# A change to a kernel

A Trainium2 kernel in raw Bass. Each change is traced through the code before it is run; then its result is given, and at the end why.

## The inputs

From the reference program:

~~~python
D_MODEL = 1024
BATCH = 1
SEQ = 512
DEPTH = 2
DEC_BATCH = 8
DEC_SEQ = 1
PAST_LEN = 256
PAGE_SIZE = 128
N_PAGES = PAST_LEN // PAGE_SIZE
HEAD_DIM = 64
W_A = D_MODEL // 2
W_B = D_MODEL - W_A
H_A = W_A // HEAD_DIM
H_B = W_B // HEAD_DIM
H_IDX = 4
D_IDX = 64
TOPK_MAX = 256
D_FF = 4 * D_MODEL
ROPE_THETA = 10000.0
EPS = 1e-6
Q_BLOCK = 128
RET_CHUNK = 128
COL_SIZES = (W_A, W_A, W_A, H_IDX * D_IDX, D_IDX, H_IDX, W_B, W_B, W_B, W_B)
N_IN = sum(COL_SIZES)
kernel_name = "hymba_dsa_retention_decoder_step"
F32 = jnp.float32
_drawn_inputs = setup_inputs
def setup_inputs(seed: int = 0) -> dict:
    key = jax.random.key(seed)
    ks = jax.random.split(key, 20)
    used = DEC_BATCH * N_PAGES
    n_pool = used + max(1, used // 4)
    nrm = jax.random.normal
    def gain(k, shape):
        return 1.0 + 0.05 * nrm(k, shape, F32)
    page_table = jax.random.permutation(ks[0], n_pool)[:used].reshape(DEC_BATCH, N_PAGES).astype(jnp.int32)
    return {
        "x_prompt": nrm(ks[1], (BATCH, SEQ, D_MODEL), F32),
        "x_sample": nrm(ks[2], (DEC_BATCH, DEC_SEQ, D_MODEL), F32),
        "cache_k": nrm(ks[3], (DEPTH, n_pool, PAGE_SIZE, H_A, HEAD_DIM), F32),
        "cache_v": nrm(ks[4], (DEPTH, n_pool, PAGE_SIZE, H_A, HEAD_DIM), F32),
        "cache_kidx": nrm(ks[5], (DEPTH, n_pool, PAGE_SIZE, D_IDX), F32),
        "state_ret": nrm(ks[6], (DEPTH, DEC_BATCH, H_B, HEAD_DIM, HEAD_DIM), F32),
        "page_table": page_table,
        "w_in": nrm(ks[7], (DEPTH, D_MODEL, N_IN), F32) * D_MODEL ** -0.5,
        "w_out": nrm(ks[8], (DEPTH, D_MODEL, D_MODEL), F32) * D_MODEL ** -0.5,
        "g_ret": gain(ks[9], (DEPTH, W_B)),
        "g_mix_pre": gain(ks[10], (DEPTH, D_MODEL)),
        "g_mix_post": gain(ks[11], (DEPTH, D_MODEL)),
        "g_ffn_pre": gain(ks[12], (DEPTH, D_MODEL)),
        "g_ffn_post": gain(ks[13], (DEPTH, D_MODEL)),
        "w_up": nrm(ks[14], (DEPTH, D_MODEL, D_FF), F32) * D_MODEL ** -0.5,
        "w_down": nrm(ks[15], (DEPTH, D_FF, D_MODEL), F32) * D_FF ** -0.5,
    }
def setup_inputs(seed=0):
    import zlib
    import numpy as np
    out = dict(_drawn_inputs(seed))
    spreads = {}
    factors = {}
    for name, (base, spread) in spreads.items():
        noise = np.random.default_rng([zlib.crc32(name.encode()), seed]).standard_normal(out[name].shape)
        drawn = base * np.exp(spread * noise) if base else spread * noise
        out[name] = __import__('jax').numpy.asarray(drawn.astype(out[name].dtype))
    for name, factor in factors.items():
        out[name] = (out[name] * factor).astype(out[name].dtype)
    return out
~~~

## The kernel

This version passes the check below. Parts that the changes do not touch are left out, as marked.

~~~python
import numpy as np
import concourse.bass as bass
from concourse import mybir
from contextlib import ExitStack
F32 = mybir.dt.float32
I32 = mybir.dt.int32
ALU = mybir.AluOpType
ACT = mybir.ActivationFunctionType
AX_X = mybir.AxisListType.X
D = 1024
DEPTH = 2
SEQ = 512
# ... lines 13 to 18 left out
NH = 8
NI = 4
FF = 4 * D
P = 128
# ... lines 23 to 26 left out
NT = SEQ // P
# ... lines 28 to 30 left out
W = 512
# ... lines 32 to 44 left out
P_SLOTS = 4
# ... lines 46 to 48 left out
MARK = -3e38
ATT_SCALE = HD ** -0.5
# ... lines 51 to 136 left out
PER_LAYER = dict(
    proj_done=40, tok_mm=2, tr_mm=19, ts_mm=3, dot_mm=12, sdot_mm=1, wm_mm=1, ssc_mm=1, cache_used=16,
    vrep_mm=1, spt_mm=1, att_mm=32, pt_mm=32, pv_mm=32, as_mm=1, ra_mm=8, su_mm=4, o_mm=4, bt_mm=5, mt_done=16,
    stat_mm=6, st_mm=168, tok_std=6, proj_read=40, tr_read=19, ts_read=3, dot_read=12, srelu_done=1,
    wm_ready=1, sp_exp=2, vrep_ready=2, spt_ready=1, p_exp=32, pt_ready=32, as_read=1, blk_read=4, gate_exp=5,
    gstd_ready=5, bt_read=5, sq_ready=64, wo_read=16, std_ready=6, h_ready=32, p1_ready=24, c11_act=20, f11_ready=16,
    f22_ready=16, f21_ready=16, f12_ready=16, rtok_ready=2, rope_done=25, wx_ready=1, comb_done=12, bias_ready=3,
    ssc_read=1, sbias_ready=1, smx_ready=2, sp_ready=2, om_ready=2, att_read=32, p_ready=32, gate_ready=5,
    kbd_ready=4, attm_ready=8, sbd_ready=4, qtd_ready=3, o_read=5, gvar_ready=5, b_ready=5, sret_ready=1, sopart=1,
    rstd_ready=6, x_ready=32, hn_ready=16, ht_ready=16, u2_ready=24, u3_ready=24, c22_ready=24, c21_ready=24,
    c12_ready=24, ft_ready=64, c11_dve=4, dn_ready=16, knew_done=8, gain_ready=5, osq_ready=5,
    pads_ready=2, sq_used=54, s_ready=96, kidx_in=256, gains_in=32, state_in=16, out_ki=32, out_k=32, out_v=32,
    out_r=48, bounce=64, bounce_o=16, w_slot0=208, w_slot1=208, w_slot2=224, w_slot3=224, c_slot0=128, c_slot1=128,
    c_slot2=128, c_slot3=128)
def item_bank(n):
    return n % 2
def square_first(norm, h, k):
    return [s for s in SQUARES if s[0:2] == (norm, h)][0] == (norm, h, k)
def square_direct(norm, h, k):
    return (norm, h) == (4, 1) and k in (4, 6)
def squares_of(layer):
    return [s for s in SQUARES if s[0] < 5 or layer < DEPTH - 1]
def square_number(layer, norm, h, k):
    order = squares_of(layer)
    n = order.index((norm, h, k)) + 1
    return n, sum(1 for s in order[0:n] if not square_first(*s) and not square_direct(*s))
def counter():
    n = {}
    def up(sem):
        n[sem.num] = n.get(sem.num, 0) + 1
        return n[sem.num]
    return n, up
def build(nc, x, w_idx, w_all, gains, g_first, g_ret, cache_k, cache_v, cache_ki, state, pages, tab_cos, tab_sin,
          dmask, k_decay, q_decay, c_decay, s_gamma, ident, expand, select, diag, causal, sum_parts,
          y, k_out, v_out, ki_out, ret_out, ks_out, vs_out, kis_out, rets_out):
    ctx = ExitStack()
    with ctx:
        def sb(name, shape, dt=F32):
            return ctx.enter_context(nc.sbuf_tensor(name, shape, dt))
        x_feat = sb("x_feat", [P, KD, TOK])
        h_feat = sb("h_feat", [P, KD, TOK])
        mix = sb("mix", [P, KD, TOK])
        wring = [sb(f"wring{i}", [P, UNIT]) for i in range(SLOTS)]
        BIG = 4 * TILES * W + 3 * 4 * SEQ
        FFT, SUM_AT, SUM_SET = (KD + FT) * TOK, BIG + 2368, 1024
        arena = sb("arena", [P, BIG + CSLOTS * 4 * L + 3 * W + 256 + 384 + 512])
        big = arena[:, 0:BIG]
        osb = big[:, 0:KD * TOK].rearrange("p (j n) -> p j n", n=TOK)
        ff = big[:, KD * TOK:(FT + KD) * TOK].rearrange("p (j n) -> p j n", n=TOK)
        TW = 2 * WIDE + SEQ // 2
        def sums_of(a, at, n):
            v = a[:, at:at + n * TW].rearrange("p (j n) -> p j n", n=TW)
            return v[:, :, 0:WIDE], v[:, :, WIDE:2 * WIDE], v[:, :, 2 * WIDE:TW]
        ft2, ft3, ft4 = sums_of(arena, FFT, FT // 2)
        at = [0]
        def part(size, **kw):
            at[0] += size
            return big[:, at[0] - size:at[0]].rearrange("p (t n) -> p t n", **kw)
        kT = part(4 * SEQ, n=SEQ)
        zr = [part(TILES * W, n=W) for _ in range(2)]
        v_tok = part(TILES * W, n=W)
        gate = part(TILES * W, n=W)
        qT = part(4 * SEQ, n=SEQ)
        kbd = part(NT * W, n=W)
        mix_flat = mix.rearrange("p j n -> p (j n)")
        ht2, ht3, ht4 = sums_of(mix_flat, 0, KD // 2)
        p1_more = sb("p1_more", [P, EARLY - P1_SLOTS, WIDE])
        p1_more_flat = p1_more.rearrange("p i n -> p (i n)")
        qiT = kbd[:, 0:2, :]
        kdup = sb("kdup", [P, NT, P])
        wi = sb("wi", [P, TILES, NI])
        causal_bias = sb("causal_bias", [P, P])
        CACHE = CSLOTS * 4 * L
        sel_bias = arena[:, BIG + CACHE + 3 * W:BIG + CACHE + 3 * W + 256 + 384 + 512]
        masks = [causal_bias[:, 0:P], sel_bias[:, 0:256], sel_bias[:, 256:640], sel_bias[:, 640:1152]]
        top8 = sb("top8", [P, 8])
        s_sbw = [sb(f"s_sb{i}", [P, TOK]) for i in range(2)]
        s_sb = [a[:, 0:W] for a in s_sbw]
        p_sbw = [sb(f"p_sb{i}", [P, TOK]) for i in range(2)]
        p_sb = [a[:, 0:W] for a in p_sbw] + [p1_more_flat[:, i * W:(i + 1) * W] for i in range(P_SLOTS - 2)]
        pt_sbw = [sb("pt_sb0", [P, TOK]), sb("pt_sb1", [P, 2 * WIDE])]
        pt_sb = [a[:, 0:W] for a in pt_sbw]
        temps = arena[:, BIG + CACHE:BIG + CACHE + 3 * W]
        sqr = [pt_sbw[1][:, i * WIDE:(i + 1) * WIDE] for i in range(2)]
        attm = temps[:, 0:NH * P].rearrange("p (h n) -> p h n", n=P)
        qTd = temps[:, NH * P:NH * P + 4 * P].rearrange("p (h n) -> p h n", n=P)
        raw = [temps[:, i * W:(i + 1) * W] for i in range(3)]
        rt = p_sb
# ... lines 225 to 231 stand in the diff
        u2s = [std[:, 0:WIDE], p_sbw[1][:, 0:WIDE]]
        u3s = [upd[:, 0:WIDE], rstd_ffn[:, 0:WIDE]]
        p1s = sb("p1s", [P, P1_SLOTS, WIDE])
        p1_flat = p1s.rearrange("p i n -> p (i n)")
        rope_tmp = osq = rstd_ffn[:, 0:W]
        std_tok = sb("std_tok", [P, TILES])
        rtok = sb("rtok", [P, 3, TILES])
        gate_flat = gate.rearrange("p t n -> p (t n)")
        kit = gate_flat[0:HD, 0:NB * L].rearrange("p (b k) -> p b k", k=L)
        qis = sb("qis", [HD, NB, 32])
        wx = sb("wx", [NB, 2, P]); wm = sb("wm", [P, 2, NB])
        rs = p1_flat[:, 0:2 * L].rearrange("p (g k) -> p g k", k=L)
        works = p1_flat[0:NB, 2 * L:3 * L]; bias_s = p1_flat[0:NB, 3 * L:4 * L]
        tops = sb("tops", [NB, 8])
        qs = sb("qs", [P, NB, P]); kTs = sb("kTs", [P, 4, NB])
        caches = arena[:, BIG:BIG + CACHE]
        cring = [caches[:, i * 4 * L:(i + 1) * 4 * L] for i in range(CSLOTS)]
        st = caches[:, 0:2048]
        ps_s = rs
        mxs = sb("mxs", [P, 2]); nms = sb("nms", [P, 2]); sms = sb("sms", [P, 2]); ris = sb("ris", [P, 2])
        vrep = gate[:, 0:2, :]
        pts = gate[:, 2, :].rearrange("p (i n) -> p i n", n=P)
        qr = sb("qr", [P, 32]); kr = sb("kr", [P, 32]); vr = sb("vr", [P, HD])
        op = sb("op", [P, HD]); op2 = caches[0:NB, 2048:3072].rearrange("p (h j e) -> p h j e", h=NH, j=2); o_s = s_sb[1][0:NB]
        gcol = sb("gcol", [P, 4, KD]); gfirst = sb("gfirst", [P, KD]); gret = sb("gret", [P, W])
        cosT = sb("cosT", [P, TILES, HD]); sinT = sb("sinT", [P, TILES, HD])
        dm = sb("dm", [P, NH, P]); kdec = sb("kdec", [P, NH]); qdec = sb("qdec", [P, 4, P])
        cdec = sb("cdec", [P, 4]); gam = sb("gam", [P, 1])
        idn = sb("idn", [P, P]); exps = sb("exps", [NB, 2, P]); sel = sb("sel", [P, 2, NB])
        dg = sb("dg", [P, NH]); ones = sb("ones", [P, P]); eps = sb("eps", [P, 1])
        pg = sb("pg", [1, NB * NPAGES], I32)
        ps = ctx.enter_context(nc.psum_tensor("ps", [P, 8, 512], F32))
        per_layer = {}
        def sem(name):
            s = ctx.enter_context(nc.semaphore(name))
            if name in PER_LAYER:
                per_layer[s.num] = PER_LAYER[name]
            return s
        const_in = sem("const_in"); tabs_in = sem("tabs_in"); zeroed = sem("zeroed"); y_out = sem("y_out")
        x_in = [sem(f"x_in{i}") for i in range(len(X_CUTS) - 1)]
        gfirst_in = sem("gfirst_in")
        first_w = [sem(f"first_w{i}") for i in range(len(W_CUTS) - 1)]
        pages_in = sem("pages_in")
        first_sq = sem("first_sq")
        first_sum = sem("first_sum")
        first_h = sem("first_h")
        gains_in = sem("gains_in")
        next_w = [sem(f"next_w{i}") for i in range(2)]
        kidx_in = sem("kidx_in")
        state_in = sem("state_in")
        last_upd = sem("last_upd")
        y_mm = sem("y_mm")
        y_read = sem("y_read")
        sq_ready = sem("sq_ready")
        sq_used = sem("sq_used")
        stat_mm = sem("stat_mm")
        std_ready = sem("std_ready")
        rstd_ready = sem("rstd_ready")
        tok_mm = sem("tok_mm")
        tok_std = sem("tok_std")
        rtok_ready = sem("rtok_ready")
        h_ready = sem("h_ready")
        proj_done = sem("proj_done")
        proj_read = sem("proj_read")
        rope_done = sem("rope_done")
        tr_mm = sem("tr_mm")
        tr_read = sem("tr_read")
        ts_mm = sem("ts_mm")
        ts_read = sem("ts_read")
        dot_mm = sem("dot_mm")
        dot_read = sem("dot_read")
        comb_done = sem("comb_done")
        sdot_mm = sem("sdot_mm")
        srelu_done = sem("srelu_done")
        wx_ready = sem("wx_ready")
        wm_mm = sem("wm_mm")
        wm_ready = sem("wm_ready")
        ssc_mm = sem("ssc_mm")
# ... lines 310 to 324 left out
        att_mm = sem("att_mm")
        att_read = sem("att_read")
        p_exp = sem("p_exp")
# ... lines 328 to 380 left out
        dve_step = sem("dve_step")
# ... lines 382 to 401 left out
        def past(s):
            return now[0] * per_layer.get(s.num, 0)
# ... lines 404 to 512 left out
        def _(pe):
# ... lines 514 to 679 left out
            def attend(i):
# ... lines 681 to 695 left out
                if i < NT * NH and i % 2 == 0:
# ... lines 697 to 699 left out
                    else:
                        pe.wait_ge(att_read, past(att_read) + i)
                    for e in range(2):
                        rr = slice(e * HD, (e + 1) * HD)
                        mm(ps[:, 4 + e, 0:(b + 1) * P], qT[rr, h // 2, b * P:(b + 1) * P], kT[rr, h // 2, 0:(b + 1) * P],
                           start=True, stop=True).then_inc(att_mm, 1)
                if 3 <= i < NT * NH + 3:
# ... lines 707 to 712 left out
                    for m in range(j // NH + 1):
                        last = nc.tensor.transpose(ps[:, 2 + j % 2, m * P:(m + 1) * P], p_sb[j % P_SLOTS][:, m * P:(m + 1) * P], idn[:])
# ... lines 715 to 802 left out
            def beside_vb(i, k):
                if i == 0 and k % 2:
                    if k == 1:
                        pe.wait_ge(rope_done, past(rope_done) + 5 * TILES)
                        pe.wait_ge(att_read, past(att_read) + NT * NH)
# ... lines 808 to 942 left out
        def _(act):
# ... lines 944 to 948 left out
            for k in range(KD):
                act.wait_ge(x_in[cut_of(X_CUTS, k)], 16)
                nc.scalar.activation(h_feat[:, k, :], x_feat[:, k, :], ACT.Copy, scale=gfirst[:, k:k + 1]).then_inc(first_h, 1)
# ... lines 952 to 986 left out
                act.wait_ge(tok_mm, past(tok_mm) + h + 1)
                if h == 0:
                    nc.scalar.activation(std_tok[:, 0:2], ps[:, 6, 0:2], ACT.Sqrt, bias=eps[:]).then_inc(tok_std, 1)
                else:
                    nc.scalar.activation(std_tok[:, 2:NT], ps[:, 7, 2:NT], ACT.Sqrt, bias=eps[:]).then_inc(tok_std, 1)
                    for q4 in range(0, P, 32):
                        rr = slice(q4, q4 + NB)
                        nc.scalar.activation(std_tok[rr, NT:TILES], ps[rr, 7, NT:TILES], ACT.Sqrt, bias=eps[rr]).then_inc(tok_std, 1)
            def next_input(h, k):
                act.wait_ge(x_ready, past(x_ready) + (2 + h) * KD + k + 1)
                nc.scalar.activation(h_feat[:, k, HALVES[h]], x_feat[:, k, HALVES[h]], ACT.Copy,
                                     scale=gcol[:, 3, k:k + 1]).then_inc(h_ready, 1)
            def next_square(h, k):
                square(5, h, k, x_feat[:, k, HALVES[h]])
            def normed(norm, h, k, n):
                act.wait_ge(x_ready, past(x_ready) + n)
                nc.scalar.activation(h_feat[:, k, HALVES[h]], x_feat[:, k, HALVES[h]], ACT.Copy,
                                     scale=gcol[:, 1, k:k + 1]).then_inc(h_ready, 1)
                square(norm, h, k, x_feat[:, k, HALVES[h]])
            def evacuate(c, i):
                t = tile_order(c)[i]
                n, r = c * TILES + i, rows(t)
                if (c, i) in ((0, 0), (0, 2)):
                    act.wait_ge(rtok_ready, past(rtok_ready) + (2 if i else 1))
                act.wait_ge(proj_done, past(proj_done) + n + 1)
                if c in (3, 7):
                    dst, sc = v_tok[0:r, t, :], 0
                elif c == 6:
                    dst, sc = gate[0:r, t, :], 0
                else:
                    m = {0: 0, 1: 1, 2: 2, 4: 3, 5: 4}[c] * TILES + t
                    if m >= 3:
                        act.wait_ge(rope_done, past(rope_done) + m - 2)
                    dst, sc = raw[m % 3][0:r, 0:(W if c else W_IDX - NI)], (1 if c == 5 else 0)
                pieces = sample_cols(c) if t == NT else [(0, W if c else W_IDX)]
                for g, (c0, c1) in enumerate(pieces):
                    rr, end = slice(32 * g, 32 * g + r), (W if c else W_IDX - NI)
                    if c1 > end:
                        nc.scalar.activation(wi[0:r, t, :], ps[rr, proj_bank(n), end - c0:c1 - c0], ACT.Copy,
                                             scale=rtok[rr, 2, t:t + 1]).then_inc(act_step, 1)
                        act.wait_ge(act_step, up(act_step))
                        c1 = end
                    done = proj_read if g == len(pieces) - 1 else act_step
                    nc.scalar.activation(dst[:, c0:c1], ps[rr, proj_bank(n), 0:c1 - c0], ACT.Copy,
                                         scale=rtok[rr, sc, t:t + 1]).then_inc(done, 1)
                    act.wait_ge(done, up(done))
                if c == 6:
                    if t >= 3:
                        act.wait_ge(gate_ready, past(gate_ready) + t - 2)
                    elif t == 0:
                        act.wait_ge(rope_done, past(rope_done) + 5 * TILES)
                    nc.scalar.activation(raw[t % 3][0:r], gate[0:r, t, :], ACT.Exp, scale=-1.0).then_inc(gate_exp, 1)
                    act.wait_ge(gate_exp, up(gate_exp))
            def take_groups(dsts):
                for d in dsts:
                    act.wait_ge(tr_mm, counts.get(tr_read.num, 0) + 1)
                    src = ps[:, 4 + (counts.get(tr_read.num, 0) - past(tr_read)) % 2, :]
                    if d is kdup:
                        keys = src[0:HD].rearrange("p (b n) -> p b n", n=P)
                        nc.scalar.activation(kdup[0:HD], keys, ACT.Copy).then_inc(act_step, 1)
                        act.wait_ge(act_step, up(act_step))
                        nc.scalar.activation(kdup[HD:P], keys, ACT.Copy).then_inc(tr_read, 1)
                        act.wait_ge(tr_read, up(tr_read))
                    else:
                        nc.scalar.activation(d, src, ACT.Copy).then_inc(tr_read, 1)
                        act.wait_ge(tr_read, up(tr_read))
            def attend(i):
                if i >= 12 and (i - 12) % NH == 0:
                    block_out((i - 12) // NH)
                if 3 <= i < NT * NH + 3:
                    j = i - 3
                    act.wait_ge(pt_mm, past(pt_mm) + j + 1)
                    if j >= 2:
                        act.wait_ge(pv_mm, past(pv_mm) + j - 1)
                    n = (j // NH + 1) * P
                    nc.scalar.activation(pt_sb[j % 2][:, 0:n], ps[:, 2 + j % 2, 0:n], ACT.Copy).then_inc(pt_ready, 1)
                    act.wait_ge(pt_ready, up(pt_ready))
                if i < NT * NH:
                    n = (i // NH + 1) * P
# ... lines 1066 to 1072 stand in the diff
                nc.scalar.activation(mix[:, 0:4, b * P:(b + 1) * P], ps[:, 6 + b % 2, :].rearrange("p (h n) -> p h n", h=4),
                                     ACT.Copy).then_inc(blk_read, 1)
                act.wait_ge(blk_read, up(blk_read))
            def gn_root(t):
                act.wait_ge(gvar_ready, past(gvar_ready) + t + 1)
                r = rows(t)
                nc.scalar.activation(gn_var[0:r, t, :], gn_var[0:r, t, :], ACT.Sqrt, bias=eps[0:r], scale=1.0 / HD).then_inc(gstd_ready, 1)
                act.wait_ge(gstd_ready, up(gstd_ready))
            def turned(t):
                act.wait_ge(bt_mm, past(bt_mm) + t + 1)
                r = rows(t)
                nc.scalar.activation(mix[:, 4:8, token_cols(t)], ps[:, 3, 0:4 * r].rearrange("p (h n) -> p h n", h=4),
                                     ACT.Copy).then_inc(bt_read, 1)
                act.wait_ge(bt_read, up(bt_read))
            def take_item(n):
                kind, m, h, u = ITEMS[n]
                act.wait_ge(mt_done, past(mt_done) + n + 1)
                bank = ps[:, item_bank(n), 0:span(h)]
                square(2, h, m, bank)
                nc.scalar.activation(osb[:, m, HALVES[h]], bank, ACT.Copy, scale=gcol[:, 0, m:m + 1]).then_inc(wo_read, 1)
                act.wait_ge(wo_read, up(wo_read))
            def keep_p1(q):
                act.wait_ge(st_mm, past(st_mm) + product_number(q, 1))
                if q >= EARLY:
                    act.wait_ge(u3_ready, past(u3_ready) + q - P1_SLOTS + 1)
                nc.scalar.activation(p1_at(q)[:, 0:SEQ // 2], ps[:, BANKS[q]["X"], 0:SEQ // 2], ACT.Copy).then_inc(p1_ready, 1)
                act.wait_ge(p1_ready, up(p1_ready))
            def take_c11(q):
                m, h = quad(q, "11")
                act.wait_ge(st_mm, past(st_mm) + product_number(q, 2))
                src = ps[:, BANKS[q]["X"], 0:SEQ // 2]
                if STAGES[q][0] == "up":
                    f = ff[:, m, HALVES[h]]
                    nc.scalar.activation(f, src, ACT.Relu).then_inc(c11_act, 1)
                    act.wait_ge(c11_act, up(c11_act))
                    nc.scalar.activation(f, f, ACT.Square).then_inc(f11_ready, 1)
                    act.wait_ge(f11_ready, up(f11_ready))
                else:
                    nc.scalar.activation(osb[:, m, HALVES[h]], src, ACT.Copy).then_inc(c11_act, 1)
                    act.wait_ge(c11_act, up(c11_act))
            def relu_square(q, which, summed, done):
                m, h = quad(q, which)
                f = ff[:, m, HALVES[h]]
                act.wait_ge(summed, past(summed) + q + 1)
                nc.scalar.activation(f, f, ACT.Relu).then_inc(act_step, 1)
                act.wait_ge(act_step, up(act_step))
                nc.scalar.activation(f, f, ACT.Square).then_inc(done, 1)
                act.wait_ge(done, up(done))
            def final_square(q, which):
                m, h = quad(q, which)
                act.wait_ge(dn_ready, past(dn_ready) + down_ready(q, which))
                square(4, h, m, osb[:, m, HALVES[h]])
            for l in range(DEPTH):
                now[0] = l
                if l == 0:
                    token_roots(0)
                    token_roots(1)
                    for i in range(2):
                        evacuate(0, i)
                for i in range(2, TILES):
                    evacuate(0, i)
                evacuate(1, 0)
                take_groups([qiT[:, 0, :], qiT[:, 1, :], kdup])
                act.wait_ge(ts_mm, past(ts_mm) + 1)
                nc.scalar.activation(qis[:, :, 0:NI], ps[0:HD, 7, 0:NI * NB].rearrange("p (h b) -> p b h", b=NB), ACT.Copy).then_inc(act_step, 1)
                act.wait_ge(act_step, up(act_step))
                nc.scalar.activation(kit[:, :, PAST], ps[0:HD, 7, NI * NB:(NI + 1) * NB], ACT.Copy).then_inc(ts_read, 1)
                act.wait_ge(ts_read, up(ts_read))
                act.dma_start(ki_out[bass.ds(l, 1)].rearrange("a (t p) n -> p (a t) n", p=P), zr[0][:, 0:NT, NI * HD:(NI + 1) * HD]).then_inc(out_ki, 16)
                act.dma_start(kis_out[bass.ds(l, 1)].rearrange("a p n -> (a p) n"), zr[0][0:NB, NT, NI * HD:(NI + 1) * HD]).then_inc(out_ki, 16)
                for j in range(3 * NI):
                    b = 1 + j // NI
                    act.wait_ge(dot_mm, past(dot_mm) + j + 1)
                    if j >= 2:
                        act.wait_ge(comb_done, past(comb_done) + j - 1)
                    nc.scalar.activation(s_sb[j % 2][:, 0:(b + 1) * P], ps[:, 4 + j % 2, 0:(b + 1) * P], ACT.Relu).then_inc(dot_read, 1)
                    act.wait_ge(dot_read, up(dot_read))
                    if j % 4 == 3:
                        evacuate(1, 1 + j // 4)
# ... lines 1152 to 1179 left out
                for g in range(2):
                    act.wait_ge(smx_ready, past(smx_ready) + g + 1)
                    nc.scalar.activation(ps_s[:, g, :], ps[:, 2 + g, 0:L], ACT.Exp, bias=nms[:, g:g + 1],
                                         scale=ATT_SCALE, accum_out=sms[:, g:g + 1]).then_inc(sp_exp, 1)
# ... lines 1184 to 1339 left out
                    next_input(1, 3)
                    now[0] = l + 1
                    evacuate(0, 0)
                    now[0] = l
                    next_input(1, 4)
                    next_square(1, 1)
                    next_input(1, 5)
                    now[0] = l + 1
                    evacuate(0, 1)
                    now[0] = l
                    next_input(1, 6)
                    next_square(1, 2)
                    next_input(1, 7)
                    for k in range(3, KD):
                        next_square(1, k)
                    now[0] = l + 1
                    token_roots(1)
                    now[0] = l
                act.wait_ge(out_ki, past(out_ki) + 32)
                act.wait_ge(out_r, past(out_r) + 48)
        @block.vector
        def _(dve):
            v = nc.vector
            v.memset(ones[:], 1.0 / D)
            v.memset(eps[:], EPS)
            for k in range(1, KD):
                dve.wait_ge(first_sq, k + 1)
                if k >= 2:
                    dve.wait_ge(first_sum, k - 1)
                v.tensor_tensor(ssum[:], ssum[:], (pt_sbw[1][:, 0:TOK], p_sbw[1])[k % 2][:], ALU.add).then_inc(first_sum, 1)
            dve.wait_ge(first_sum, KD - 1)
            v.memset(std_tok[:], 1.0)
            v.memset(s_bd[:], 0.0)
            v.memset(qis[:], 0.0)
            v.memset(qs[:], 0.0)
            v.memset(wx[:], 0.0)
            dve.drain().then_inc(zeroed, 1)
            dve.wait_ge(zeroed, 1)
            counts, up = counter()
            def inverse(h, dst):
                dve.wait_ge(std_ready, counts.get(rstd_ready.num, 0) + 1)
                v.reciprocal(dst[:, HALVES[h]], std[:, HALVES[h]]).then_inc(rstd_ready, 1)
                dve.wait_ge(rstd_ready, up(rstd_ready))
            def rope(c, i):
                j, nh = {0: 0, 1: 1, 2: 2, 4: 3, 5: 4}[c], (NH if c else NI + 1)
                z, t, r = zr[j % 2], i, rows(i)
                dve.wait_ge(proj_read, past(proj_read) + c * TILES + t + 1)
                a = raw[(j * TILES + t) % 3][0:r, 0:nh * HD].rearrange("p (h d) -> p h d", d=HD)
                zt = z[0:r, t, 0:nh * HD]
                t2 = rope_tmp[0:r, 0:nh * HD].rearrange("p (h d) -> p h d", d=HD)
                cs = cosT[0:r, t:t + 1, :].to_broadcast([r, nh, HD])
                sn = sinT[0:r, t:t + 1, :].to_broadcast([r, nh, HD])
                v.tensor_tensor(zt.rearrange("p (h d) -> p h d", d=HD), a, cs, ALU.mult).then_inc(dve_step, 1)
                dve.wait_ge(dve_step, up(dve_step))
                v.tensor_tensor(t2[:, :, 0:32], a[:, :, 32:64], sn[:, :, 0:32], ALU.mult).then_inc(dve_step, 1)
                dve.wait_ge(dve_step, up(dve_step))
                v.tensor_tensor(t2[:, :, 32:64], a[:, :, 0:32], sn[:, :, 32:64], ALU.mult).then_inc(dve_step, 1)
                dve.wait_ge(dve_step, up(dve_step))
                v.tensor_tensor(zt, zt, rope_tmp[0:r, 0:nh * HD], ALU.add).then_inc(rope_done, 1)
                dve.wait_ge(rope_done, up(rope_done))
            def combine(j):
                b, h = 1 + j // NI, j % NI
                dve.wait_ge(dot_read, past(dot_read) + j + 1)
                r = s_sb[j % 2][:, 0:(b + 1) * P]
                if h == 0:
                    v.tensor_scalar(sc[b], r, wi[:, b, 0:1], None, ALU.mult).then_inc(comb_done, 1)
                    dve.wait_ge(comb_done, up(comb_done))
                else:
                    v.scalar_tensor_tensor(sc[b], r, wi[:, b, h:h + 1], sc[b], ALU.mult, ALU.add).then_inc(comb_done, 1)
                    dve.wait_ge(comb_done, up(comb_done))
                if h == NI - 1:
                    v.tensor_tensor(sc[b][:, b * P:(b + 1) * P], sc[b][:, b * P:(b + 1) * P], causal_bias[:], ALU.add).then_inc(dve_step, 1)
                    dve.wait_ge(dve_step, up(dve_step))
            def select_top(w, t8, rounds):
                for _ in range(rounds):
                    v.max(t8, w).then_inc(dve_step, 1)
                    dve.wait_ge(dve_step, up(dve_step))
                    v.match_replace(w, t8, w, MARK).then_inc(dve_step, 1)
                    dve.wait_ge(dve_step, up(dve_step))
# ... lines 1419 to 1441 stand in the diff
                    dve.wait_ge(p_ready, up(p_ready))
            def sigmoid(t, part):
                r = rows(t)
                e = raw[t % 3][0:r]
                if part == 0:
                    dve.wait_ge(gate_exp, past(gate_exp) + t + 1)
                    v.tensor_scalar(e, e, 1.0, None, ALU.add).then_inc(dve_step, 1)
                    dve.wait_ge(dve_step, up(dve_step))
                if part < 2:
                    lo = e[:, part * W // 2:(part + 1) * W // 2]
                    v.reciprocal(lo, lo).then_inc(dve_step, 1)
                    dve.wait_ge(dve_step, up(dve_step))
                if part == 2:
                    dve.wait_ge(gain_ready, past(gain_ready) + t + 1)
                    v.tensor_tensor(gate[0:r, t, :], gate[0:r, t, :], e, ALU.mult).then_inc(gate_ready, 1)
                    dve.wait_ge(gate_ready, up(gate_ready))
            def decayed_keys(t):
                v.tensor_tensor(kbd[:, t, :].rearrange("p (h d) -> p h d", d=HD), zr[0][:, t, :].rearrange("p (h d) -> p h d", d=HD),
                                kdec[:].rearrange("p (h o) -> p h o", o=1).to_broadcast([P, NH, HD]), ALU.mult).then_inc(kbd_ready, 1)
                dve.wait_ge(kbd_ready, up(kbd_ready))
            stv = st[:].rearrange("p (d e) -> p d e", e=HD)
            def sample_state(q):
                d8 = slice(8 * q, 8 * q + 8)
                tv = rt[0][:].rearrange("p (d e) -> p d e", e=HD)
                if q == 0:
                    dve.wait_ge(bounce, past(bounce) + 64)
                    dve.wait_ge(state_in, past(state_in) + 16)
                v.tensor_tensor(tv, kr[:, d8].rearrange("p (d o) -> p d o", o=1).to_broadcast([P, 8, HD]),
                                vr[:].rearrange("p (o e) -> p o e", o=1).to_broadcast([P, 8, HD]), ALU.mult).then_inc(dve_step, 1)
                dve.wait_ge(dve_step, up(dve_step))
                sq = st[:, 512 * q:512 * (q + 1)]
                done = sret_ready if q == 3 else dve_step
                v.scalar_tensor_tensor(sq, sq, gam[:], rt[0][:], ALU.mult, ALU.add).then_inc(done, 1)
                dve.wait_ge(done, up(done))
                v.tensor_tensor(tv, stv[:, d8, :], qr[:, d8].rearrange("p (d o) -> p d o", o=1).to_broadcast([P, 8, HD]), ALU.mult).then_inc(dve_step, 1)
                dve.wait_ge(dve_step, up(dve_step))
                dst = op[:] if q == 0 else rt[1][:, 0:HD]
                v.tensor_reduce(dst, rt[0][:].rearrange("p (d e) -> p e d", e=HD), AX_X, ALU.add).then_inc(dve_step, 1)
                dve.wait_ge(dve_step, up(dve_step))
                if q:
                    done = sopart if q == 3 else dve_step
                    v.tensor_tensor(op[:], op[:], rt[1][:, 0:HD], ALU.add).then_inc(done, 1)
                    dve.wait_ge(done, up(done))
            def decay_scores(c):
                for g in range(2):
                    dve.wait_ge(ra_mm, past(ra_mm) + 2 * c + g + 1)
                    if c and g == 0:
                        dve.wait_ge(o_mm, past(o_mm) + c)
                    v.tensor_tensor(attm[:, g:NH:2, :], ps[:, 4 + g, :].rearrange("p (h n) -> p h n", h=4),
                                    dm[:, g:NH:2, :], ALU.mult).then_inc(attm_ready, 1)
                    dve.wait_ge(attm_ready, up(attm_ready))
            def next_state(c):
                dve.wait_ge(su_mm, past(su_mm) + c + 1)
                dve.wait_ge(o_mm, past(o_mm) + c + 1)
                su = ps[:, 2, :].rearrange("p (h n) -> p h n", h=4)
                for e in range(2):
                    rr, cc = slice(HD * e, HD * e + HD), slice(HD * e, HD * e + HD)
                    done = sbd_ready if e else dve_step
                    if c == 0:
                        v.tensor_copy(s_bd[rr, :, cc], su[rr, :, cc]).then_inc(done, 1)
                        dve.wait_ge(done, up(done))
                    else:
                        cd = cdec[:].rearrange("p (h o) -> p h o", o=1).to_broadcast([P, 4, HD])
                        v.tensor_tensor(s_tmp[rr], s_bd[rr, :, cc], cd[rr], ALU.mult).then_inc(dve_step, 1)
                        dve.wait_ge(dve_step, up(dve_step))
                        v.tensor_tensor(s_bd[rr, :, cc], s_tmp[rr], su[rr, :, cc], ALU.add).then_inc(done, 1)
                        dve.wait_ge(done, up(done))
                if c < NT - 1:
                    v.tensor_tensor(qTd[:], qT[:, :, (c + 1) * P:(c + 2) * P], qdec[:], ALU.mult).then_inc(qtd_ready, 1)
                    dve.wait_ge(qtd_ready, up(qtd_ready))
            oc = zr[1]
            def centre(t):
                r = rows(t)
                o = ps[:, 6 + t % 2, :] if t < NT else o_s[:]
                ov = o.rearrange("p (h d) -> p h d", d=HD)
                v.tensor_reduce(gn_mu[0:r, t, :], ov, AX_X, ALU.add).then_inc(dve_step, 1)
                dve.wait_ge(dve_step, up(dve_step))
                v.tensor_scalar(gn_mu[0:r, t, :], gn_mu[0:r, t, :], 1.0 / HD, None, ALU.mult).then_inc(dve_step, 1)
                dve.wait_ge(dve_step, up(dve_step))
# ... lines 1521 to 1523 left out
            def variance(t):
                r = rows(t)
                dve.wait_ge(osq_ready, past(osq_ready) + t + 1)
                v.tensor_reduce(gn_var[0:r, t, :], osq[0:r].rearrange("p (h d) -> p h d", d=HD), AX_X, ALU.add).then_inc(gvar_ready, 1)
                dve.wait_ge(gvar_ready, up(gvar_ready))
            def finish(t):
                r = rows(t)
                dve.wait_ge(gstd_ready, past(gstd_ready) + t + 1)
                v.reciprocal(gn_var[0:r, t, :], gn_var[0:r, t, :]).then_inc(dve_step, 1)
                dve.wait_ge(dve_step, up(dve_step))
                ocv = oc[0:r, t, :].rearrange("p (h d) -> p h d", d=HD)
                v.tensor_tensor(ocv, ocv, gn_var[0:r, t, :].rearrange("p (h o) -> p h o", o=1).to_broadcast([r, NH, HD]), ALU.mult).then_inc(dve_step, 1)
                dve.wait_ge(dve_step, up(dve_step))
                v.tensor_tensor(oc[0:r, t, :], oc[0:r, t, :], gate[0:r, t, :], ALU.mult).then_inc(b_ready, 1)
                dve.wait_ge(b_ready, up(b_ready))
            def update(g, h, k):
                hc = HALVES[h]
                if g == 0:
                    v.tensor_tensor(upd[:, hc], osb[:, k, hc], rstd_post[:, hc], ALU.mult).then_inc(dve_step, 1)
                else:
                    v.scalar_tensor_tensor(upd[:, hc], osb[:, k, hc], gcol[:, g, k:k + 1], rstd_post[:, hc], ALU.mult, ALU.mult).then_inc(dve_step, 1)
                dve.wait_ge(dve_step, up(dve_step))
                v.tensor_tensor(x_feat[:, k, hc], x_feat[:, k, hc], upd[:, hc], ALU.add).then_inc(x_ready, 1)
# ... lines 1547 to 1549 left out
            def normalise(h, k):
                dve.wait_ge(h_ready, past(h_ready) + KD * h + k + 1)
                v.tensor_tensor(h_feat[:, k, HALVES[h]], h_feat[:, k, HALVES[h]], rstd_ffn[:, HALVES[h]], ALU.mult).then_inc(hn_ready, 1)
# ... lines 1553 to 1587 left out
            def second_sum(q):
                dve.wait_ge(st_mm, past(st_mm) + product_number(q, 6))
                dve.wait_ge(p1_ready, past(p1_ready) + q + 1)
                v.tensor_tensor(u2s[q % 2], ps[:, BANKS[q]["Y"], 0:WIDE], p1_at(q), ALU.add).then_inc(u2_ready, 1)
                dve.wait_ge(u2_ready, up(u2_ready))
            def third_sum(q):
                y, p1 = ps[:, BANKS[q]["Y"], 0:WIDE], p1_at(q)
                if adds_up(q):
                    x, bank = place(q, "11"), ps[:, BANKS[q]["X"], 0:SEQ // 2]
                    dve.wait_ge(st_mm, past(st_mm) + product_number(q, 2))
                    v.tensor_tensor(x, x, bank, ALU.add).then_inc(c11_dve, 1)
# ... lines 1599 to 1602 left out
                v.tensor_tensor(u3s[q % 2], y, p1, ALU.add).then_inc(u3_ready, 1)
                dve.wait_ge(u3_ready, up(u3_ready))
                if adds_up(q):
                    for which, u in (("21", u3s[q % 2][:, 0:SEQ // 2]), ("22", u3s[q % 2]), ("12", u2s[q % 2])):
                        o = place(q, which)
                        v.tensor_tensor(o, o, u, ALU.add).then_inc(dve_step, 1)
                        dve.wait_ge(dve_step, up(dve_step))
            def take_c22(q):
                dve.wait_ge(st_mm, past(st_mm) + product_number(q, 5))
                o = place(q, "22")
                v.tensor_tensor(o, o if adds_up(q) else u3s[q % 2], ps[:, BANKS[q]["W"], 0:WIDE], ALU.add).then_inc(c22_ready, 1)
# ... lines 1614 to 1619 left out
            def take_c12(q):
                dve.wait_ge(st_mm, past(st_mm) + product_number(q, 3))
                o = place(q, "12")
                v.tensor_tensor(o, o if adds_up(q) else u2s[q % 2], ps[:, BANKS[q]["W"], 0:WIDE], ALU.add).then_inc(c12_ready, 1)
# ... lines 1624 to 1629 left out
            def token_scales(h):
                dve.wait_ge(tok_std, past(tok_std) + (6 if h else 1))
                ts = slice(2, TILES) if h else slice(0, 2)
                v.reciprocal(rtok[:, 0, ts], std_tok[:, ts]).then_inc(dve_step, 1)
                dve.wait_ge(dve_step, up(dve_step))
                v.tensor_scalar(rtok[:, 1, ts], rtok[:, 0, ts], HD ** -0.5, None, ALU.mult).then_inc(dve_step, 1)
                dve.wait_ge(dve_step, up(dve_step))
                v.tensor_scalar(rtok[:, 2, ts], rtok[:, 0, ts], NI ** -0.5 * HD ** -0.5, None, ALU.mult).then_inc(rtok_ready, 1)
                dve.wait_ge(rtok_ready, up(rtok_ready))
            sc = masks
            for l in range(DEPTH):
# ... lines 1641 to 1654 left out
                v.tensor_tensor(wx[:].rearrange("b g (q h) -> b (g q) h", h=32)[:, :, 0:NI],
                                exps[:].rearrange("b g (q h) -> b (g q) h", h=32)[:, :, 0:NI],
                                wv.to_broadcast([NB, NB, NI]), ALU.mult).then_inc(wx_ready, 1)
# ... lines 1658 to 1676 left out
                v.tensor_scalar(bias_s[:], works[:], MARK, NEG, ALU.not_equal, ALU.mult).then_inc(sbias_ready, 1)
# ... lines 1678 to 1686 left out
                for g in range(2):
# ... lines 1688 to 1690 left out
                    v.tensor_scalar(nms[:, g:g + 1], mxs[:, g:g + 1], -ATT_SCALE, None, ALU.mult).then_inc(smx_ready, 1)
                    dve.wait_ge(smx_ready, up(smx_ready))
                select_top(sc[3], top8[:], 2)
                for g in range(2):
                    dve.wait_ge(sp_exp, past(sp_exp) + g + 1)
                    v.reciprocal(ris[:, g:g + 1], sms[:, g:g + 1]).then_inc(dve_step, 1)
                    dve.wait_ge(dve_step, up(dve_step))
                    v.tensor_scalar(ps_s[:, g, :], ps_s[:, g, :], ris[:, g:g + 1], None, ALU.mult).then_inc(sp_ready, 1)
# ... lines 1699 to 1704 left out
                for g in range(2):
                    dve.wait_ge(cache_used, past(cache_used) + NB + 4 * g + 4)
                    dve.wait_ge(vrep_ready, past(vrep_ready) + g + 1)
                    v.scalar_tensor_tensor(vrep[:, g, :], vrep[:, g, :], ps_s[:, g, PAST:L], ps[:, 2 + g, :],
                                           ALU.mult, ALU.add).then_inc(dve_step, 1)
                    dve.wait_ge(dve_step, up(dve_step))
                    vg = vrep[:, g, :].rearrange("p (h d) -> p h d", d=HD)
                    v.tensor_tensor(vg, vg, dg[:].rearrange("p (h o) -> p h o", o=1).to_broadcast([P, NH, HD]), ALU.mult).then_inc(om_ready, 1)
# ... lines 1713 to 1736 left out
                for c in range(NT):
# ... lines 1738 to 1744 left out
                    if c == 3:
                        dve.wait_ge(bounce_o, past(bounce_o) + 16)
                        v.tensor_tensor(o_s[:].rearrange("b (h e) -> b h e", e=HD), op2[:, :, 0, :], op2[:, :, 1, :], ALU.add).then_inc(dve_step, 1)
# ... lines 1748 to 1818 left out
                for k in range(KD if l == DEPTH - 1 else 0):
                    o = osb[:, k, HALVES[1]]
                    v.scalar_tensor_tensor(o, o, gcol[:, 2, k:k + 1], rstd_post[:, HALVES[1]], ALU.mult, ALU.mult).then_inc(last_upd, 1)
# ... lines 1822 to 1828 left out
        def _(pool):
            pool.wait_ge(zeroed, 1)
            counts, up = counter()
            def centred_squares(t):
# ... lines 1833 to 1836 left out
                nc.gpsimd.tensor_tensor(osq[0:r], zr[1][0:r, t, :], zr[1][0:r, t, :], ALU.mult).then_inc(osq_ready, 1)
                pool.wait_ge(osq_ready, up(osq_ready))
            def add_square(norm, h, k):
# ... lines 1840 to 1842 left out
                if not square_first(norm, h, k):
                    hc = HALVES[h]
                    added = square_number(now[0], norm, h, k)[1]
                    nc.gpsimd.tensor_tensor(ssum[:, hc], ssum[:, hc], sqr[added % 2][:, 0:span(h)], ALU.add).then_inc(sq_used, 1)
                    pool.wait_ge(sq_used, up(sq_used))
            def sum_pair(q, n):
# ... lines 1849 to 1858 left out
                dst, in0, in1, op = {1: (s1, a21, a22, ALU.add), 2: (s2, s1, a11, ALU.subtract),
# ... lines 1860 to 1868 left out
            for l in range(DEPTH):
# ... lines 1870 to 1878 left out
                for t in range(TILES):
                    r = rows(t)
                    pool.wait_ge(gate_exp, past(gate_exp) + t + 1)
                    nc.gpsimd.tensor_tensor(gate[0:r, t, :], gate[0:r, t, :], gret[0:r, :], ALU.mult).then_inc(gain_ready, 1)
# ... lines 1883 to 2002 left out
~~~

## The check

Each version is built for the chip and then run in the instruction-level simulator with its race detector on. The run must end, and the outputs must be finite and agree with the reference within bounds. A version can fail by a data race, a semaphore race, a deadlock, NaN or inf, wrong values, a read of memory that it has not written, or a refusal by the build. The simulator fills memory that was never written with NaN and refuses most reads of bytes that still belong to an earlier tile.

## Change 1, to the kernel above

~~~diff
--- before.py
+++ after.py
@@ -225,7 +225,7 @@
         s_bd = sb("s_bd", [P, 4, P])
         s_tmp = s_sb[0][:, 0:4 * HD].rearrange("p (h d) -> p h d", d=HD)
         mx = sb("mx", [P, 2]); neg_mx = sb("neg_mx", [P, 2])
-        rsum = sb("rsum", [P, 2]); rinv = sb("rinv", [P, 2])
+        rsum = sb("rsum", [P, P_SLOTS]); rinv = sb("rinv", [P, 2])
         gn_mu = sb("gn_mu", [P, TILES, NH]); gn_var = sb("gn_var", [P, TILES, NH])
         ssum, std, upd = pt_sbw[0], s_sbw[0], s_sbw[1]
         rstd_post, rstd_ffn = p_sbw[0], sb("rstd_ffn", [P, TOK])
@@ -1066,7 +1066,7 @@
                     act.wait_ge(att_read, past(att_read) + i + 1)
                     nc.scalar.activation(p_sb[i % P_SLOTS][:, 0:n], s_sb[i % 2][:, 0:n], ACT.Exp,
                                          bias=neg_mx[:, i % 2:i % 2 + 1], scale=ATT_SCALE,
-                                         accum_out=rsum[:, i % 2:i % 2 + 1]).then_inc(p_exp, 1)
+                                         accum_out=rsum[:, i % P_SLOTS:i % P_SLOTS + 1]).then_inc(p_exp, 1)
                     act.wait_ge(p_exp, up(p_exp))
             def block_out(b):
                 act.wait_ge(pv_mm, past(pv_mm) + NH * (b + 1))
@@ -1419,23 +1419,26 @@
             def block_mask(b):
                 v.tensor_scalar(sc[b], sc[b], MARK, NEG, ALU.not_equal, ALU.mult).then_inc(bias_ready, 1)
                 dve.wait_ge(bias_ready, up(bias_ready))
+            def masked_max(i):
+                b, c = i // NH, i % 2
+                n = (b + 1) * P
+                dve.wait_ge(att_mm, past(att_mm) + i + 1)
+                if i >= 2:
+                    dve.wait_ge(p_exp, past(p_exp) + i - 1)
+                v.tensor_tensor_reduce(out=s_sb[c][:, 0:n], in0=ps[:, 4 + c, 0:n], in1=masks[b],
+                                       scale=1.0, scalar=-3e38, op0=ALU.add, op1=ALU.max, accum_out=mx[:, c:c + 1]).then_inc(dve_step, 1)
+                dve.wait_ge(dve_step, up(dve_step))
+                v.tensor_scalar(neg_mx[:, c:c + 1], mx[:, c:c + 1], -ATT_SCALE, None, ALU.mult).then_inc(att_read, 1)
+                dve.wait_ge(att_read, up(att_read))
             def attend(i):
-                if i < NT * NH:
-                    b, c = i // NH, i % 2
-                    n = (b + 1) * P
-                    dve.wait_ge(att_mm, past(att_mm) + i + 1)
-                    if i >= 2:
-                        dve.wait_ge(p_exp, past(p_exp) + i - 1)
-                    v.tensor_tensor_reduce(out=s_sb[c][:, 0:n], in0=ps[:, 4 + c, 0:n], in1=masks[b],
-                                           scale=1.0, scalar=-3e38, op0=ALU.add, op1=ALU.max, accum_out=mx[:, c:c + 1]).then_inc(dve_step, 1)
-                    dve.wait_ge(dve_step, up(dve_step))
-                    v.tensor_scalar(neg_mx[:, c:c + 1], mx[:, c:c + 1], -ATT_SCALE, None, ALU.mult).then_inc(att_read, 1)
-                    dve.wait_ge(att_read, up(att_read))
+                if i < NT * NH and i % 2 == 0:
+                    masked_max(i)
+                    masked_max(i + 1)
                 if 1 <= i <= NT * NH:
                     j = i - 1
                     n, c = (j // NH + 1) * P, j % 2
                     dve.wait_ge(p_exp, past(p_exp) + j + 1)
-                    v.reciprocal(rinv[:, c:c + 1], rsum[:, c:c + 1]).then_inc(dve_step, 1)
+                    v.reciprocal(rinv[:, c:c + 1], rsum[:, j % P_SLOTS:j % P_SLOTS + 1]).then_inc(dve_step, 1)
                     dve.wait_ge(dve_step, up(dve_step))
                     p = p_sb[j % P_SLOTS][:, 0:n]
                     v.tensor_scalar(p, p, rinv[:, c:c + 1], None, ALU.mult).then_inc(p_ready, 1)
~~~

### Trace

1. Hunks in order.
 - `rsum` becomes `[P, P_SLOTS]`, that is `[P, 4]`. `rinv` stays `[P, 2]`.
 - The ACT exponential's `accum_out` goes from column `i % 2` to `i % P_SLOTS`.
 - The DVE score step becomes `masked_max(i)`. It touches PSUM banks 4 and 5, `s_sb`, `mx`, `neg_mx`, `att_mm`, `p_exp`, `att_read` and `dve_step`.
 - `attend(i)` runs `masked_max(i)` and `masked_max(i + 1)` on even `i` and none on odd `i`. The reciprocal reads column `j % P_SLOTS`.

2. Allocation and operands. `rsum` grows by 8 bytes per partition, and the sum of all tensors cannot be formed because sizes are left out. `rsum[:, i % P_SLOTS:i % P_SLOTS + 1]` stays a `[P, 1]` fp32 SBUF column, with starts 0, 4, 8 and 12 bytes, all element-aligned. Columns 2 and 3 are new: are they written before they are read? Item 2's exponential writes column 2, and `dve.wait_ge(p_exp, past(p_exp) + j + 1)` with j = 2 waits for it. The Trainium skill's ScalarE tables page describes the accumulator output as the sum of results along the free dimension, so it does not depend on earlier contents of the column as columns 0 and 1 are used here. No printed memset covers any of the four.

3. The DVE order by hand.
 - attend(0): max 0, max 1.
 - attend(1): normalise 0.
 - attend(2): max 2, max 3, normalise 1.
 - attend(3): normalise 2.
 - attend(16): max 16, max 17, normalise 15.
 - attend(30): max 30, max 31, normalise 29.
 - attend(31): normalise 30.
 - attend(32): normalise 31 only, since `i < NT * NH` is false.
 Each of the 32 maxima occurs once and in order, so `att_read` still gains 32 per layer, as `PER_LAYER` says, and `p_ready` gains 32. `dve_step` is counted by `up`, and each increment is waited for immediately.

4. Block boundaries. Can `masked_max(i + 1)` need a mask not yet made? NH is 8, so i = 8, 16 and 24 are even and i + 1 is in the same block: 16 and 17 both use `masks[2]`. The pair begins exactly where the first item of that block began before. The loop that calls `attend` and `block_mask` is left out, but a mask in time for item 8b is in time for 8b + 1.

5. Overwriting `s_sb` and `neg_mx`. Does max 3 in attend(2) overwrite slot 1 while exponential 1 still reads it? `dve.wait_ge(p_exp, past(p_exp) + i - 1)` with i = 3 asks for 2, which is exponentials 0 and 1 complete. For max 17 it asks for 16, so exponential 15 is done; for max 31 it asks for 30, so exponential 29 is done. Both slots are protected by that line. `mx` and `rinv` are DVE-only, and every producer is followed by a semaphore wait.

6. The first pair. Max 1 used to follow normalise 0, which waited for `p_exp` 1; that transitive ordering is gone. What else held `s_sb[1]`? ACT's `Relu` wrote it for the odd dots, the last being j = 11. `combine(11)` waited on `dot_read` 12 and then read it on DVE, followed by a wait on `comb_done`. Both that write and that read precede max 1 in DVE order. In layer 1 the later aliases `upd` and `o_s` come earlier still, before those dots. No ACT access of slot 1 lies between in the printed lines.

7. PSUM. PE emits both scores of a pair in one even trip: with `e` = 0 into bank 4 and `e` = 1 into bank 5, each incrementing `att_mm`. Max 0 waits for 1, max 1 for 2. DVE may read bank 4 while PE writes bank 5; the Trainium skill's PSUM page says different banks do not collide. The next pair waits `att_read` at i: at i = 2 both earlier reads are finished, because `att_read` is attached to the `neg_mx` operation, issued after the `dve_step` wait on the PSUM read.

8. `rsum` reuse. With maxima ahead, exponential 3 may start on `att_read` 4, before normalise 1 has run. Under two columns it would overwrite column 1, still needed by item 1. Now exponential 3 uses column 3 and item 1 keeps column 1. The next writer of column 1 is exponential 5. It waits `att_read` 6, which is given in attend(4), after attend(2) normalised item 1. For exponential 31, column 3, the previous owner is item 27, normalised in attend(28); `att_read` 32 comes in attend(30). ACT also waits `pt_mm` for item i - 3, itself behind the normalisation of i - 3. Four columns suffice.

9. `p_sb` reuse. Can exponential 5 overwrite `p_sb[1]` while PE transposes item 1? ACT's `act.wait_ge(pt_mm, past(pt_mm) + j + 1)` with j = 2 at i = 5 requires transposes 0, 1 and 2 complete. Exponential i + 1 running beside normalise i - 1 touches slots that differ by 2 modulo 4. Neither overlap shares bytes.

10. Deadlock. attend(i), even, now needs `att_mm` i + 2 and `p_exp` i before normalise i - 1. At i = 4: max 5 needs score 5 and exponential 3. Score 5 is issued by PE at trip 4 ahead of that trip's transpose, after PE trip 3 (transpose 0, whose `p_ready` came in DVE attend(1)), and it needs `att_read` 4, given in attend(2). Exponential 3 needs `att_read` 4 and `pt_mm` 1, both available. At i = 30: exponential 29 needs `pt_mm` 27, item 26, normalised in attend(27); score 31 needs `att_read` 30 from attend(28), and PE trip 29's transpose is item 26. The PE product lines are left out; the ACT copy for item 26 precedes exponential 29, and its `pv_mm` 25 concerns items up to 24. Normalise i - 1 already waited for `p_exp` i, so the sole added wait is on a score issued together with its partner.

11. Users of the final `att_read`. `beside_vb` waits for 32, now reached before normalise 29 rather than before normalise 30. At that moment banks 4 and 5 have been read fully by the last max. The probabilities for items 29 to 31 live in `p_sb`, and their transposes are gated by their own line, left out. Other waits on the count cannot be inspected.

12. Weighing. The riskiest access is the exponential's early write of `rsum` and `p_sb` while DVE lags by two items. `i % P_SLOTS` together with the `pt_mm` wait closes it, and the `p_exp` wait inside `masked_max` closes the scores. No fault remains on the printed lines; a pass is expected, with the left-out interleaving as the residual risk.

Verdict before the run: it passes the check (chance of passing: 91 in 100).

### Result

The version passed the check. It also gave the right result on a Trainium2 chip.

## Why change 1 passed

A near version failed with a data race:

~~~text
RaceCondition: Single-core race (core 0)
WRITE(rsum) without proper synchronization with prior op READ(rsum) which is DVE instruction #252, but this WRITE is only synchronized with DVE instructions through #251.
Prior Instruction I-9775 : DVE Reciprocal wait:S[p_exp]>=2 out=[dt.float32@rinv_set+1:[[2, 128], [1, 1]]] in=[dt.float32@rsum_set+1:[[2, 128], [1, 1]]]  update:S[dve_step]++1
[cut]
~~~

From that version to this one:

~~~diff
--- before.py
+++ after.py
@@ -226,5 +226,5 @@
         s_tmp = s_sb[0][:, 0:4 * HD].rearrange("p (h d) -> p h d", d=HD)
         mx = sb("mx", [P, 2]); neg_mx = sb("neg_mx", [P, 2])
-        rsum = sb("rsum", [P, 2]); rinv = sb("rinv", [P, 2])
+        rsum = sb("rsum", [P, P_SLOTS]); rinv = sb("rinv", [P, 2])
         gn_mu = sb("gn_mu", [P, TILES, NH]); gn_var = sb("gn_var", [P, TILES, NH])
         ssum, std, upd = pt_sbw[0], s_sbw[0], s_sbw[1]
@@ -1067,5 +1067,5 @@
                     nc.scalar.activation(p_sb[i % P_SLOTS][:, 0:n], s_sb[i % 2][:, 0:n], ACT.Exp,
                                          bias=neg_mx[:, i % 2:i % 2 + 1], scale=ATT_SCALE,
-                                         accum_out=rsum[:, i % 2:i % 2 + 1]).then_inc(p_exp, 1)
+                                         accum_out=rsum[:, i % P_SLOTS:i % P_SLOTS + 1]).then_inc(p_exp, 1)
                     act.wait_ge(p_exp, up(p_exp))
             def block_out(b):
@@ -1439,5 +1439,5 @@
                     n, c = (j // NH + 1) * P, j % 2
                     dve.wait_ge(p_exp, past(p_exp) + j + 1)
-                    v.reciprocal(rinv[:, c:c + 1], rsum[:, c:c + 1]).then_inc(dve_step, 1)
+                    v.reciprocal(rinv[:, c:c + 1], rsum[:, j % P_SLOTS:j % P_SLOTS + 1]).then_inc(dve_step, 1)
                     dve.wait_ge(dve_step, up(dve_step))
                     p = p_sb[j % P_SLOTS][:, 0:n]
~~~

With the maxima issued in pairs, `attend(2)` on DVE runs max 2 and max 3 before it normalises item 1. `att_read` 4, all that exponential 3 awaits from DVE, therefore comes before the reciprocal that reads item 1's sum.

With two columns, exponential 3 writes `rsum` column 1 through `accum_out` while that read may be outstanding. The near version's message fits: the prior read is the `Reciprocal` with `wait:S[p_exp]>=2`, item 1, DVE #252, and the write is ordered only through #251. By the code #251 is likely max 3's `neg_mx` operation; the message does not name the writer, likely exponential 3.

`accum_out=rsum[:, i % P_SLOTS:i % P_SLOTS + 1]` and the matching reciprocal separate them: item 1 keeps column 1, exponential 3 uses column 3. Column 1 is next written by exponential 5, which needs `att_read` 6 from `attend(4)`, after `attend(2)` normalised item 1.

In the kernel before the change two columns sufficed, because max 3 ran in `attend(3)`, after the normalisation in `attend(2)`, so `att_read` 4 covered it.

The deciding rule comes from the code and the message: a semaphore value covers only the DVE instructions up to the one that gave it. The chip run also gave the right result.

The trace in hindsight. The forecast was right. Step 8 decided it: it named exponential 3 running ahead of normalise 1, the column 1 overwrite under two columns, and the reuse by exponential 5 behind `att_read` 6. The near version's message confirms that hazard.

Step 6 is false in "Max 1 used to follow normalise 0": in the old `attend(1)` max 1 was issued first and normalise 0 (j = 0) after it, so no such ordering existed to lose. The step's later argument about `s_sb[1]` does not need it.

Steps 4, 10 and 11 touched left-out lines: the `attend` and `block_mask` loop, PE's product lines, and the gating of transposes. The pass settles those doubts for the simulator's check.

To carry over. When a producer step is moved ahead of the previous item's consumer on one engine, recount for every buffer rotated by item number which consumer the released semaphore value still covers, small accumulator columns included.
